# Reload of the residual input across the boundary between prompt attention and the merge stage, with its completion semaphore

A Trainium2 kernel in raw Bass, reviewed for correctness before it was run.

## The reference

~~~python
import math
import jax
import jax.numpy as jnp
from jax import lax
import numpy as np
D_MODEL = 1024
BATCH = 1
SEQ = 1024
DEPTH = 1
DEC_BATCH = 8
DEC_SEQ = 1
PAST_LEN = 2048
PAGE_SIZE = 128
N_HEADS = 8
KV_HEADS = 2
HEADS_PER_GROUP = N_HEADS // KV_HEADS
HEAD_DIM = 64
Q_DIM = N_HEADS * HEAD_DIM
KV_DIM = KV_HEADS * HEAD_DIM
CMP_LEN = 32
CMP_STRIDE = 16
CMP_HID = 2 * HEAD_DIM
SEL_LEN = 64
N_SEL_BLOCKS = 16
WINDOW = 512
Q_BLOCK = 128
GM_GROUPS = 4
GM_CHUNK = 128
GM_DIM = D_MODEL // 2
GM_GROUP_DIM = GM_DIM // GM_GROUPS
D_FF = -(-8 * D_MODEL // (3 * 256)) * 256
PLE_DIM = 256
N_BUCKETS = 32
MAX_DISTANCE = 128
EPS = 1e-6
NEG_INF = -1e30
FORCE_SCORE = 1e6
IN_DIM = Q_DIM + 6 * KV_DIM + 3 * N_HEADS + 2 * GM_DIM + 2 * D_MODEL
kernel_name = 'nsa_gmlp_parallel_hybrid_step'
def rms_norm(x, g):
    xf = x.astype(jnp.float32)
    y = xf * lax.rsqrt(jnp.mean(xf * xf, axis=-1, keepdims=True) + EPS)
    return (y * g.astype(jnp.float32)).astype(x.dtype)
def layer_norm(x, g, b):
    xf = x.astype(jnp.float32)
    mu = jnp.mean(xf, axis=-1, keepdims=True)
    var = jnp.mean(jnp.square(xf - mu), axis=-1, keepdims=True)
    y = (xf - mu) * lax.rsqrt(var + EPS)
    return (y * g.astype(jnp.float32) + b.astype(jnp.float32)).astype(x.dtype)
def t5_bucket(dist):
    dist = jnp.maximum(dist, 0)
    max_exact = N_BUCKETS // 2
    ratio = jnp.log(jnp.maximum(dist, 1).astype(jnp.float32) / max_exact) / math.log(MAX_DISTANCE / max_exact)
    large = jnp.minimum(max_exact + (ratio * (N_BUCKETS - max_exact)).astype(jnp.int32), N_BUCKETS - 1)
    return jnp.where(dist < max_exact, dist, large)
def rel_bias_heads(rel_bias, dist):
    b = rel_bias[t5_bucket(dist)].astype(jnp.float32)
    return b.reshape(dist.shape + (KV_HEADS, HEADS_PER_GROUP)).transpose(2, 3, 0, 1)
def masked_softmax(s, mask):
    p = jax.nn.softmax(jnp.where(mask, s, NEG_INF), axis=-1)
    return jnp.where(mask, p, 0.0)
def compress_rows(rows, pe, w1, w2):
    bsz, t = rows.shape[:2]
    n_sub = CMP_LEN // CMP_STRIDE
    nc = (t - CMP_LEN) // CMP_STRIDE + 1
    ns = nc + n_sub - 1
    sub = rows[:, :ns * CMP_STRIDE].reshape(bsz, ns, CMP_STRIDE, KV_HEADS, HEAD_DIM)
    sub = sub.transpose(0, 1, 3, 2, 4).reshape(bsz, ns, KV_HEADS, CMP_STRIDE * HEAD_DIM)
    w1s = w1.reshape(n_sub, CMP_STRIDE * HEAD_DIM, CMP_HID)
    pre = pe.reshape(-1) @ w1
    for j in range(n_sub):
        pre = pre + sub[:, j:j + nc] @ w1s[j]
    return jax.nn.silu(pre) @ w2
def compress_kv(rows, comp_w):
    pe_k, w1_k, w2_k, pe_v, w1_v, w2_v = comp_w
    kc = compress_rows(rows[:, :, 0], pe_k, w1_k, w2_k)
    vc = compress_rows(rows[:, :, 1], pe_v, w1_v, w2_v)
    cend = jnp.arange(kc.shape[1]) * CMP_STRIDE + CMP_LEN - 1
    return kc, vc, cend
def selection_blocks(rows):
    bsz, t = rows.shape[:2]
    nsel = -(-t // SEL_LEN)
    rows = jnp.pad(rows, ((0, 0), (0, nsel * SEL_LEN - t), (0, 0), (0, 0), (0, 0)))
    blk = rows.reshape(bsz, nsel, SEL_LEN, 2, KV_HEADS, HEAD_DIM).transpose(3, 0, 4, 1, 2, 5)
    return blk[0], blk[1]
def nsa_attend(q, qpos, kc, vc, cend, ks_blk, vs_blk, kw, vw, wpos, gate, rel_bias):
    bsz, nq = q.shape[:2]
    nsel = ks_blk.shape[2]
    scale = HEAD_DIM ** -0.5
    s_c = jnp.einsum('bqghd,bngd->bghqn', q, kc).astype(jnp.float32) * scale
    s_c = s_c + rel_bias_heads(rel_bias, qpos[:, None] - cend[None, :])
    p_c = masked_softmax(s_c, cend[None, :] <= qpos[:, None])
    o_c = jnp.einsum('bghqn,bngd->bqghd', p_c.astype(vc.dtype), vc)
    ci = jnp.arange(kc.shape[1])[:, None] * CMP_STRIDE
    sj = jnp.arange(nsel)[None, :] * SEL_LEN
    overlap = ((ci <= sj + SEL_LEN - 1) & (ci + CMP_LEN - 1 >= sj)).astype(jnp.float32)
    imp = jnp.einsum('bghqn,nj->bgqj', p_c, overlap)
    blk = jnp.arange(nsel)[None, :]
    qblk = (qpos // SEL_LEN)[:, None]
    forced = (blk == 0) | (blk == qblk) | (blk == qblk - 1)
    score = jnp.where(forced, FORCE_SCORE, jnp.where(blk <= qblk, imp, -FORCE_SCORE))
    _, idx = lax.top_k(score, min(N_SEL_BLOCKS, nsel))
    bi = jnp.arange(bsz)[:, None, None, None]
    gi = jnp.arange(KV_HEADS)[None, :, None, None]
    k_sel = ks_blk[bi, gi, idx]
    v_sel = vs_blk[bi, gi, idx]
    tpos = idx[..., None] * SEL_LEN + jnp.arange(SEL_LEN)
    qp = qpos[None, None, :, None, None]
    tbl = rel_bias.reshape(N_BUCKETS, KV_HEADS, HEADS_PER_GROUP)
    b_s = tbl[t5_bucket(qp - tpos), gi[..., None]].astype(jnp.float32)
    s_s = jnp.einsum('bqghd,bgqkld->bghqkl', q, k_sel).astype(jnp.float32) * scale
    s_s = s_s + b_s.transpose(0, 1, 5, 2, 3, 4)
    nk = idx.shape[-1] * SEL_LEN
    p_s = masked_softmax(s_s.reshape(bsz, KV_HEADS, HEADS_PER_GROUP, nq, nk),
                         (tpos <= qp).reshape(bsz, KV_HEADS, 1, nq, nk))
    o_s = jnp.einsum('bghqm,bgqmd->bqghd', p_s.astype(v_sel.dtype),
                     v_sel.reshape(bsz, KV_HEADS, nq, nk, HEAD_DIM))
    dw = qpos[:, None] - wpos[None, :]
    s_w = jnp.einsum('bqghd,bkgd->bghqk', q, kw).astype(jnp.float32) * scale
    s_w = s_w + rel_bias_heads(rel_bias, dw)
    p_w = masked_softmax(s_w, (dw >= 0) & (dw <= WINDOW) & (wpos[None, :] >= 0))
    o_w = jnp.einsum('bghqk,bkgd->bqghd', p_w.astype(vw.dtype), vw)
    g = jax.nn.sigmoid(gate.astype(jnp.float32))
    o = g[..., 0:1] * o_c + g[..., 1:2] * o_s + g[..., 2:3] * o_w
    return o.astype(q.dtype).reshape(bsz, nq, Q_DIM)
def nsa_prompt(q, gate, cmp, slc, win, comp_w, rel_bias):
    bsz, seq = q.shape[:2]
    kc, vc, cend = compress_kv(cmp, comp_w)
    ks_blk, vs_blk = selection_blocks(slc)
    win_pad = jnp.pad(win, ((0, 0), (WINDOW, 0), (0, 0), (0, 0), (0, 0)))
    n_qb = seq // Q_BLOCK
    q_b = q.reshape((bsz, n_qb, Q_BLOCK) + q.shape[2:]).swapaxes(0, 1)
    g_b = gate.reshape((bsz, n_qb, Q_BLOCK) + gate.shape[2:]).swapaxes(0, 1)
    def one_block(args):
        q_blk, g_blk, b = args
        start = b * Q_BLOCK
        qpos = start + jnp.arange(Q_BLOCK)
        kv_w = lax.dynamic_slice_in_dim(win_pad, start, WINDOW + Q_BLOCK, axis=1)
        wpos = start - WINDOW + jnp.arange(WINDOW + Q_BLOCK)
        return nsa_attend(q_blk, qpos, kc, vc, cend, ks_blk, vs_blk,
                          kv_w[:, :, 0], kv_w[:, :, 1], wpos, g_blk, rel_bias)
    o = lax.map(one_block, (q_b, g_b, jnp.arange(n_qb)))
    o = o.swapaxes(0, 1).reshape(bsz, seq, Q_DIM)
    return o, win[:, seq - min(WINDOW, seq):]
def nsa_sample(q, gate, cmp_new, slc_new, win_new, cache_cmp, cache_slc, win_buf, page_table, comp_w, rel_bias):
    bsz, nq = q.shape[:2]
    past_len = page_table.shape[1] * PAGE_SIZE
    def gather_past(cache):
        return cache[page_table].reshape(bsz, past_len, 2, KV_HEADS, HEAD_DIM)
    cmp_all = jnp.concatenate([gather_past(cache_cmp), cmp_new], axis=1)
    slc_all = jnp.concatenate([gather_past(cache_slc), slc_new], axis=1)
    win_all = jnp.concatenate([win_buf, win_new], axis=1)
    w_buf = win_buf.shape[1]
    qpos = past_len + jnp.arange(nq)
    wpos = past_len - w_buf + jnp.arange(w_buf + nq)
    kc, vc, cend = compress_kv(cmp_all, comp_w)
    ks_blk, vs_blk = selection_blocks(slc_all)
    o = nsa_attend(q, qpos, kc, vc, cend, ks_blk, vs_blk,
                   win_all[:, :, 0], win_all[:, :, 1], wpos, gate, rel_bias)
    return o, win_all[:, nq:]
def chunk_spatial_mix(v, w_s, b_s):
    bsz, t = v.shape[:2]
    nch = -(-t // GM_CHUNK)
    vp = jnp.pad(v, ((0, 0), (0, nch * GM_CHUNK - t), (0, 0)))
    vp = vp.reshape(bsz, nch, GM_CHUNK, GM_GROUPS, GM_GROUP_DIM)
    w = w_s * jnp.tril(jnp.ones((GM_CHUNK, GM_CHUNK), w_s.dtype))
    s = jnp.einsum('gts,bcsgd->bctgd', w, vp) + b_s.T[None, None, :, :, None]
    return s.reshape(bsz, nch * GM_CHUNK, GM_DIM)[:, :t]
def trunk_layer(x, ple, attend, ln_mix_pre, w_in, gm_ln_g, gm_ln_b, gm_ws, gm_bs,
                w_branch_nsa, w_branch_gm, w_out, ln_mix_post, ln_ffn_pre, w_ffn_gate,
                w_ffn_up, w_ffn_down, ln_ffn_post, w_ple, w_ple_gate, ln_ple_post):
    bsz, t, _ = x.shape
    h = rms_norm(x, ln_mix_pre)
    z = h @ w_in
    sizes = [Q_DIM, 2 * KV_DIM, 2 * KV_DIM, 2 * KV_DIM, 3 * N_HEADS, 2 * GM_DIM, 2 * D_MODEL]
    q, cmp, slc, win, gate, uv, mg = jnp.split(z, np.cumsum(sizes)[:-1].tolist(), axis=-1)
    q = q.reshape(bsz, t, KV_HEADS, HEADS_PER_GROUP, HEAD_DIM)
    gate = gate.reshape(bsz, t, KV_HEADS, HEADS_PER_GROUP, 3)
    cmp = cmp.reshape(bsz, t, 2, KV_HEADS, HEAD_DIM)
    slc = slc.reshape(bsz, t, 2, KV_HEADS, HEAD_DIM)
    win = win.reshape(bsz, t, 2, KV_HEADS, HEAD_DIM)
    o_nsa, win_state = attend(q, gate, cmp, slc, win)
    u, v = jnp.split(jax.nn.gelu(uv), 2, axis=-1)
    v = layer_norm(v, gm_ln_g, gm_ln_b)
    o_gm = u * chunk_spatial_mix(v, gm_ws, gm_bs)
    g_a, g_b = jnp.split(jax.nn.sigmoid(mg), 2, axis=-1)
    mixed = (g_a * (o_nsa @ w_branch_nsa) + g_b * (o_gm @ w_branch_gm)) @ w_out
    x = x + rms_norm(mixed, ln_mix_post)
    h2 = rms_norm(x, ln_ffn_pre)
    f = (jax.nn.silu(h2 @ w_ffn_gate) * (h2 @ w_ffn_up)) @ w_ffn_down
    x = x + rms_norm(f, ln_ffn_post)
    e = ple @ w_ple
    x = x + rms_norm(jax.nn.sigmoid(x @ w_ple_gate) * e, ln_ple_post)
    return x, cmp, slc, win_state, v
def setup_inputs(seed: int = 0) -> dict:
    key = jax.random.key(seed)
    keys = iter(jax.random.split(key, 48))
    def nrm(shape, scale):
        return jax.random.normal(next(keys), shape, jnp.float32) * scale
    def gain(shape):
        return 1.0 + nrm(shape, 0.05)
    n_pages = PAST_LEN // PAGE_SIZE
    n_pool = (DEC_BATCH * n_pages * 5) // 4
    w_buf = min(WINDOW, PAST_LEN)
    x_prompt = nrm((BATCH, SEQ, D_MODEL), 1.0)
    x_sample = nrm((DEC_BATCH, DEC_SEQ, D_MODEL), 1.0)
    cache_cmp_kv = nrm((DEPTH, n_pool, PAGE_SIZE, 2, KV_HEADS, HEAD_DIM), 1.0)
    cache_slc_kv = nrm((DEPTH, n_pool, PAGE_SIZE, 2, KV_HEADS, HEAD_DIM), 1.0)
    state_win_kv = nrm((DEPTH, DEC_BATCH, w_buf, 2, KV_HEADS, HEAD_DIM), 1.0)
    perm = jax.random.permutation(next(keys), n_pool)
    page_table = perm[:DEC_BATCH * n_pages].reshape(DEC_BATCH, n_pages).astype(jnp.int32)
    p_prompt = nrm((DEPTH, BATCH, SEQ, PLE_DIM), 1.0)
    p_sample = nrm((DEPTH, DEC_BATCH, DEC_SEQ, PLE_DIM), 1.0)
    return {
        'x_prompt': x_prompt,
        'x_sample': x_sample,
        'cache_cmp_kv': cache_cmp_kv,
        'cache_slc_kv': cache_slc_kv,
        'state_win_kv': state_win_kv,
        'page_table': page_table,
        'p_prompt': p_prompt,
        'p_sample': p_sample,
        'rel_bias': nrm((N_BUCKETS, N_HEADS), 0.5),
        'ln_mix_pre': gain((DEPTH, D_MODEL)),
        'w_in': nrm((DEPTH, D_MODEL, IN_DIM), D_MODEL ** -0.5),
        'cmp_pe_k': nrm((DEPTH, CMP_LEN, HEAD_DIM), 0.1),
        'cmp_w1_k': nrm((DEPTH, CMP_LEN * HEAD_DIM, CMP_HID), (CMP_LEN * HEAD_DIM) ** -0.5),
        'cmp_w2_k': nrm((DEPTH, CMP_HID, HEAD_DIM), CMP_HID ** -0.5),
        'cmp_pe_v': nrm((DEPTH, CMP_LEN, HEAD_DIM), 0.1),
        'cmp_w1_v': nrm((DEPTH, CMP_LEN * HEAD_DIM, CMP_HID), (CMP_LEN * HEAD_DIM) ** -0.5),
        'cmp_w2_v': nrm((DEPTH, CMP_HID, HEAD_DIM), CMP_HID ** -0.5),
        'gm_ln_g': gain((DEPTH, GM_DIM)),
        'gm_ln_b': nrm((DEPTH, GM_DIM), 0.02),
        'gm_ws': nrm((DEPTH, GM_GROUPS, GM_CHUNK, GM_CHUNK), GM_CHUNK ** -0.5),
        'gm_bs': gain((DEPTH, GM_GROUPS, GM_CHUNK)),
        'w_branch_nsa': nrm((DEPTH, Q_DIM, D_MODEL), Q_DIM ** -0.5),
        'w_branch_gm': nrm((DEPTH, GM_DIM, D_MODEL), GM_DIM ** -0.5),
        'w_out': nrm((DEPTH, D_MODEL, D_MODEL), D_MODEL ** -0.5),
        'ln_mix_post': gain((DEPTH, D_MODEL)),
        'ln_ffn_pre': gain((DEPTH, D_MODEL)),
        'w_ffn_gate': nrm((DEPTH, D_MODEL, D_FF), D_MODEL ** -0.5),
        'w_ffn_up': nrm((DEPTH, D_MODEL, D_FF), D_MODEL ** -0.5),
        'w_ffn_down': nrm((DEPTH, D_FF, D_MODEL), D_FF ** -0.5),
        'ln_ffn_post': gain((DEPTH, D_MODEL)),
        'w_ple': nrm((DEPTH, PLE_DIM, D_MODEL), PLE_DIM ** -0.5),
        'w_ple_gate': nrm((DEPTH, D_MODEL, D_MODEL), D_MODEL ** -0.5),
        'ln_ple_post': gain((DEPTH, D_MODEL)),
    }
def reference(x_prompt, x_sample, cache_cmp_kv, cache_slc_kv, state_win_kv, page_table,
              p_prompt, p_sample, rel_bias, ln_mix_pre, w_in, cmp_pe_k, cmp_w1_k, cmp_w2_k,
              cmp_pe_v, cmp_w1_v, cmp_w2_v, gm_ln_g, gm_ln_b, gm_ws, gm_bs, w_branch_nsa,
              w_branch_gm, w_out, ln_mix_post, ln_ffn_pre, w_ffn_gate, w_ffn_up, w_ffn_down,
              ln_ffn_post, w_ple, w_ple_gate, ln_ple_post):
    xp = x_prompt
    xs = x_sample
    pc, ps, pw, sc, ss, sw, sv = [], [], [], [], [], [], []
    for i in range(DEPTH):
        comp_w = (cmp_pe_k[i], cmp_w1_k[i], cmp_w2_k[i], cmp_pe_v[i], cmp_w1_v[i], cmp_w2_v[i])
        layer_w = (ln_mix_pre[i], w_in[i], gm_ln_g[i], gm_ln_b[i], gm_ws[i], gm_bs[i],
                   w_branch_nsa[i], w_branch_gm[i], w_out[i], ln_mix_post[i], ln_ffn_pre[i],
                   w_ffn_gate[i], w_ffn_up[i], w_ffn_down[i], ln_ffn_post[i], w_ple[i],
                   w_ple_gate[i], ln_ple_post[i])
        def attend_prompt(q, gate, cmp, slc, win, comp_w=comp_w):
            return nsa_prompt(q, gate, cmp, slc, win, comp_w, rel_bias)
        def attend_sample(q, gate, cmp, slc, win, comp_w=comp_w, i=i):
            return nsa_sample(q, gate, cmp, slc, win, cache_cmp_kv[i], cache_slc_kv[i],
                              state_win_kv[i], page_table, comp_w, rel_bias)
        xp, c_p, s_p, w_p, _ = trunk_layer(xp, p_prompt[i], attend_prompt, *layer_w)
        xs, c_s, s_s, w_s, v_s = trunk_layer(xs, p_sample[i], attend_sample, *layer_w)
        pc.append(c_p)
        ps.append(s_p)
        pw.append(w_p)
        sc.append(c_s)
        ss.append(s_s)
        sw.append(w_s)
        sv.append(v_s)
    return (xp, xs, jnp.stack(pc), jnp.stack(ps), jnp.stack(pw), jnp.stack(sc), jnp.stack(ss), jnp.stack(sw), jnp.stack(sv))
_drawn_inputs = setup_inputs
def setup_inputs(seed=0):
    import zlib
    import numpy as np
    out = dict(_drawn_inputs(seed))
    spreads = {}
    factors = {'cmp_pe_k': 27.781, 'gm_ln_b': 3.001}
    for name, (base, spread) in spreads.items():
        noise = np.random.default_rng([zlib.crc32(name.encode()), seed]).standard_normal(out[name].shape)
        drawn = base * np.exp(spread * noise) if base else spread * noise
        out[name] = jnp.asarray(drawn.astype(out[name].dtype))
    for name, factor in factors.items():
        out[name] = (out[name] * factor).astype(out[name].dtype)
    return out
~~~

## The kernel before

This version passed the check below.

Parts that the change does not touch are left out, as marked.

~~~python
import itertools
from contextlib import ExitStack
import concourse.bass as bass
from concourse import mybir
F32 = mybir.dt.float32
F32R = mybir.dt.float32r
I32 = mybir.dt.int32
ALU = mybir.AluOpType
ACT = mybir.ActivationFunctionType
AX = mybir.AxisListType.X
P = 128
D = 1024
T = 1024
B = 8
N = T + B
NT = 3
NW = N // NT
DC = D // P
TT = T // P
FFN_PARTS = (6, 6, 5, 5)
FP = max(FFN_PARTS)
KV = 768
H = 8
HD = 64
NCP = 63
NCS = 127
NSEL = 33
TOPK = 16
EPS = 1e-6
NEG = -1e30
FORCE = 1e6
Q0, KV0, GATE0, U0, V0, GA0, GB0 = 0, 512, 1280, 1304, 1816, 2328, 3352
GM = 512
OH_CMP, OH_SELF, OH_WIN = 0, NCS, NCS + B
OH_SLC = OH_WIN + 512
OH_ALL = OH_SLC + 2048
def tokens(ap):
    return ap.rearrange("p (n w) -> p n w", n=NT)
def chunks(ap, n):
    return ap.rearrange("p (c t) -> p c t", c=n)
class Core:
    pass
class Stage:
    def __init__(self, k, name):
        self.k, self.name, self.stack, self.mine = k, name, ExitStack(), []
    def __enter__(self):
        self.stack.__enter__()
        return self
    def sems(self, names):
        new = [self.k.nc.alloc_semaphore(f"{self.name}_{n}") for n in names.split()]
        self.mine += new
        return new
    def psum(self, what, shape):
        return self.stack.enter_context(self.k.nc.psum_tensor(f"{self.name}_{what}", shape, F32))
    def block(self):
        return self.stack.enter_context(self.k.nc.Block())
    def __exit__(self, *a):
        self.stack.__exit__(*a)
        self.k.used += self.mine
def build(nc, g, out, scratch, kept):
    with ExitStack() as ctx:
        k = Core()
        k.nc, k.g, k.out, k.scratch, k.kept = nc, g, out, scratch, kept
        def sb(name, shape, dt=F32):
            return ctx.enter_context(nc.sbuf_tensor(name, shape, dt))
        base = -(-nc.sbuf_base // 32) * 32
        sizes = {"X": DC * N, "H": DC * N, "Z": 21360, "W": 2048, "CW": 4096, "E": 5632}
        sb("slab", [P, sum(sizes.values()) + 8])
        start, at = {}, base
        for n, words in sizes.items():
            start[n] = at
            at += 4 * words
        def place(name, region, shape, dt=F32, skip=0):
            return nc.alloc_sbuf_tensor_at(name, shape, dt, offset=start[region] + 4 * skip)
        k.X = place("X", "X", [P, DC, N])
        k.HL = place("HL", "X", [P, DC, N], F32R)
        k.Hr = place("Hr", "H", [P, DC * N])
        k.HH = place("HH", "H", [P, DC, N], F32R)
        k.Z = place("Z", "Z", [P, 21360])
        k.AH = place("AH", "Z", [P, FP, N], F32R)
        k.AL = place("AL", "Z", [P, FP, N], F32R, FP * N)
        k.XL = place("XL", "Z", [P, DC, N], F32R)
        k.W = place("W", "W", [P, 2, DC, P])
        k.CW = place("CW", "CW", [P, 4096])
        k.WS = place("WS", "CW", [P, 2, 2, DC, P], F32R)
        k.E = place("E", "E", [P, 5632])
        k.WB = place("WB", "E", [P, 2, 4, P], F32R, 4 * N)
        k.BH = place("BH", "Z", [P, 4, N], F32R, 8 * N)
        k.OGL = place("OGL", "Z", [P, 4, N], F32R, 13104)
        k.ONL = place("ONL", "Z", [P, 4, N], F32R, 17232)
        k.first_in = ctx.enter_context(nc.semaphore("first_in"))
        k.R1 = sb("R1", [P, N])
        k.ident = sb("ident", [P, P])
        k.ones = sb("ones", [P, P])
        k.gains = sb("gains", [P, 5, DC])
        k.gtok = sb("gtok", [P, TT, 24])
        k.gfm = sb("gfm", [24, B])
        k.sel = sb("sel", [P, 496])
        k.sel_in = ctx.enter_context(nc.semaphore("sel_in"))
        k.pid = sb("pid", [P, B], I32)
        k.relb = sb("relb", [33, H])
        k.tiny = sb("tiny", [P, 16])
        k.tiny2 = sb("tiny2", [P, 8])
        k.KCS = sb("KCS", [P, 3, HD], F32R)
        k.KH = place("KH", "W", [P, 2, 2, T], F32R)
        k.KL = place("KL", "W", [P, 2, T], F32R, 4096)
        k.QT = place("QT", "H", [P, 2, 2, 2, P], F32R, 7168)
        k.QZ = sb("QZ", [P, 2, 2, 2, P], F32R)
        k.kvtok = k.Z[:, 0:9 * KV].rearrange("p (t f) -> p t f", f=KV)
        o = 9 * KV
        k.Q = chunks(k.Z[:, o:o + 4 * N], 4)
        k.KT3 = chunks(k.Z[:, o + 3 * N:o + 6 * N], 3)
        o += 4 * N
        k.KT = chunks(k.Z[:, o:o + 2 * N], 2)
        o += 2 * N
        k.OG = chunks(k.Z[:, o:o + 4 * N], 4)
        o += 4 * N
        k.ON = chunks(k.Z[:, o:o + 4 * N], 4)
        k.ONr = k.Z[:, o:o + 4 * N]
        k.XA = chunks(k.Z[:, o - 4 * N:o + 4 * N], 8)
        k.MT = chunks(k.Z[:, 0:8 * N], 8)
        k.MX = chunks(k.Z[:, 8 * N:16 * N], 8)
        k.F = chunks(k.Z[:, 2 * FP * N:(2 * FP + 8) * N], 8)
        k.sq = chunks(k.E[:, 2 * N:4 * N], 2)
        k.ssq = k.E[:, 4 * N:5 * N]
        k.wfull = [ctx.enter_context(nc.semaphore(f"weights_full_{i}")) for i in range(2)]
        k.wcount = [0, 0]
        k.vtok = k.E[:, 0:9 * GM].rearrange("p (t f) -> p t f", f=GM)
        k.KC = k.E[:, 0:9 * P].rearrange("p (b n) -> p b n", b=9)
        k.VC = k.E[:, 9 * P:18 * P].rearrange("p (b n) -> p b n", b=9)
        k.cmp_past = [k.ONr[:, 0:4096], k.Hr[:, 0:4096]]
        k.w1 = k.CW[:].rearrange("p (kv c m) -> p kv c m", kv=2, c=16)
        k.cmp_gathered = [ctx.enter_context(nc.semaphore(f"cmp_gathered_{i}")) for i in range(2)]
        k.w1_in = ctx.enter_context(nc.semaphore("w1_in"))
        k.kv_stored = ctx.enter_context(nc.semaphore("kv_stored"))
        xr = k.X[:].rearrange("p c t -> p (c t)")
        k.past = [x[:, 4096 * i:4096 * (i + 1)] for x in (xr, k.Hr) for i in range(2)]
        k.gathered = [ctx.enter_context(nc.semaphore(f"gathered_{i}")) for i in range(4)]
        k.NB = k.E[:, 2304:4352].rearrange("p (h j) -> p h j", h=H)
        k.BC = k.E[:, 4352:5304].rearrange("p (h m) -> p h m", h=H)
        k.WM = sb("WM", [P, P])
        k.att_in = ctx.enter_context(nc.semaphore("att_in"))
        k.rows_stored = ctx.enter_context(nc.semaphore("rows_stored"))
        k.prompt_in = ctx.enter_context(nc.semaphore("prompt_in"))
        k.used = []
        load_x(k)
        project(k)
        compress(k)
        forget_semaphores(k)
        sample_attention(k)
        prompt_attention(k)
        forget_semaphores(k)
        merge(k)
        out_projection(k)
        ffn(k)
        ple(k)
        store_y(k)
def load_x(k):
    nc, g = k.nc, k.g
    with Stage(k, "load") as st:
        xtok = k.Z[:, 0:9 * D].rearrange("p (t f) -> p t f", f=D)
        ps = st.psum("ps", [P, 3, 1024])
        tb = st.psum("tb", [P, 2, 512])
        x_in = st.sems(" ".join(f"x_in_{t}" for t in range(9)))
        gains_turned, gains_out, near_in, repeated, row_done, row_out, pid_done, eye_in, const_in, ones_set, transposed, copied_even, copied_odd, rel_in, rel_sub, pid_in, pid_mul, squared = st.sems(
            "gains_turned gains_out near_in repeated row_done row_out pid_done eye_in const_in ones_set transposed copied_even copied_odd rel_in rel_sub pid_in pid_mul squared")
        SQ = [k.Hr[:, D * t:D * (t + 1)] for t in range(TT)] + [k.E[:, 0:D]]
        w = g["w_in"]
        pages = k.sel[0:16, 0:B].bitcast(I32)
        sixteenth = k.sel[:, B:B + 1].bitcast(I32)
        far = k.sel[0:32, 16:16 + H]
        pages_f, sixteenth_f = k.sel[0:16, 24:24 + B], k.sel[:, 32:33]
        spread = k.sel[0:16, 40:168].rearrange("p (i s) -> p i s", i=16)
        RB = k.sel[0:33, 168:296]
        rows = k.Z[0:40, 9600:9728]
        row = k.Z[:, 9216:9600]
        copied = (copied_even, copied_odd)
        ohn = k.CW[0:33, 0:384]
        block = st.block()
        @block.sync
        def _(sp):
            sp.dma_start(k.ident[:], g["eye"]).then_inc(eye_in, 16)
            for t in range(TT):
# ... lines 184 to 292 left out
def norm_stage(k, name, src, residual=None, onto=None, spill=False, known=False):
    nc = k.nc
    with Stage(k, name) as st:
# ... lines 296 to 306 left out
        def _(sp):
            if spill:
                sp.dma_start(k.kept, k.X[:].rearrange("p c t -> p (c t)")).then_inc(spilled, 16)
                sp.wait_ge(spilled, 16)
        @block.scalar
# ... lines 312 to 451 left out
def project(k):
    nc, g, out, w = k.nc, k.g, k.out, k.g["w_in"]
    NG = 4
    with Stage(k, "proj") as st:
# ... lines 456 to 496 left out
        def _(sp):
            sp.dma_start(k.kept, k.Z[:, 13104:21360]).then_inc(spilled, 16)
            for j, (kind, i) in enumerate(tiles):
                if j < 2:
# ... lines 501 to 787 left out
def compress(k):
    nc, g = k.nc, k.g
    with Stage(k, "cmp") as st:
# ... lines 791 to 795 left out
        G = [x.rearrange("p (r f) -> p r f", r=16) for x in k.cmp_past]
        PR = [k.E[:, 2048 * i:2048 * (i + 1)] for i in range(2)]
        RG = [k.W[:].rearrange("p a c m -> p (a c m)")[:, 0:2048], k.E[:, 2816:4864]]
        TR = k.Hr[:, 4096:8192].rearrange("p (kv c g n) -> p kv c g n", kv=2, c=8, g=2)
# ... lines 800 to 944 left out
def sample_attention(k):
    nc, g = k.nc, k.g
    R = B * H
    with Stage(k, "smp") as st:
# ... lines 949 to 957 left out
        G = [x.rearrange("p (r f) -> p r f", r=16) for x in k.past]
        GW = k.CW[:].rearrange("p (j r f) -> p j r f", j=4, r=4)
# ... lines 960 to 967 left out
        QM = e[:, 0:256].rearrange("p (b x) -> p b x", b=B)
        LG = e[0:24, 256:512].rearrange("p (b x) -> p b x", b=B)
        SPREAD = e[0:64, 512:768].rearrange("p (b x) -> p b x", b=B)
        SAMPLE = e[0:B, 768:1024].rearrange("p (b x) -> p b x", b=B)
        RBP = e[0:33, 1024:1152].rearrange("p (j x) -> p j x", j=4)
        PCT = e[0:NCS, 1152:1216]
        on = [k.ONr[:, N * i:N * i + 1024] for i in range(4)]
        PA, PB, PW = on[0], on[1], on[2][:, 0:512]
        VR = on[2][:, 512:1024].rearrange("p (i v f) -> p i v f", i=2, v=2)
        PT = on[3][:, 0:640].rearrange("p (c j h) -> p c j h", c=20, j=4)
        GP4 = on[3][0:64, 640:896].rearrange("p (q m) -> p q m", q=4)
        MASK = on[3][:, 640:896].rearrange("p (i n) -> p i n", i=2)
        OH = on[3][:, 896:1024]
# ... lines 981 to 989 left out
        LGR = on[1][0:24, 528:592]
# ... lines 991 to 1347 left out
                    nc.vector.tensor_tensor(k.KL[g1_], k.KT[g1_, :, 0:T], k.KH[g1_, 1].bitcast(F32), ALU.subtract).then_inc(keys_lo1, 1)
                dve.wait_ge(new_out, 1)
                dve.wait_ge(pv_done, i + 1)
                a, b_ = VR[:, i, 0, :], VR[:, i, 1, :]
                nc.vector.scalar_tensor_tensor(out=a, in0=a, scalar=lay[:, 2:3], in1=misc[:, 0:P], op0=ALU.mult, op1=ALU.add).then_inc(o_part, 1)
                nc.vector.scalar_tensor_tensor(out=b_, in0=b_, scalar=lay[:, 5:6], in1=misc[:, P:2 * P], op0=ALU.mult, op1=ALU.add).then_inc(o_part, 1)
                nc.vector.tensor_scalar(OH, misc[:, 2 * P:3 * P], gates[:, i, 0:1], None, ALU.mult).then_inc(o_part, 1)
                dve.wait_ge(o_part, 5 * i + 3)
                nc.vector.scalar_tensor_tensor(out=OH, in0=a, scalar=F[:, 0:1], in1=OH, op0=ALU.mult, op1=ALU.add).then_inc(o_part, 1)
                dve.wait_ge(o_part, 5 * i + 4)
                nc.vector.scalar_tensor_tensor(out=OH, in0=b_, scalar=F[:, 1:2], in1=OH, op0=ALU.mult, op1=ALU.add).then_inc(o_part, 1)
                dve.wait_ge(o_turned, i + 1)
                for gr in range(2):
                    h0 = slice(gr * HD, (gr + 1) * HD)
                    nc.vector.tensor_copy(k.ON[h0, :, T + 4 * i:T + 4 * i + 4],
                                          misc[h0, 0:P].rearrange("p (j x) -> p x j", j=4)[:, 4 * gr:4 * gr + 4, :]).then_inc(o_done, 1)
                if i == 0:
                    attention_constants()
            dve.wait_ge(keys_lo1, 1)
            dve.wait_ge(cmp_set, 7)
            dve.wait_ge(edge, 2)
            dve.wait_ge(o_done, 4)
            dve.wait_ge(gates_out, 2)
            dve.wait_ge(group_out, 1)
def prompt_attention(k):
    nc = k.nc
    S = 8 * TT
    with Stage(k, "att") as st:
        sS = st.psum("slc", [P, 1024])
        sW = st.psum("win", [P, 1024])
        tp = st.psum("tp", [P, 3, 512])
        op = st.psum("op", [P, 512])
        q_hi, q_ready, scored_s, scored_w, biased, neg_s, neg_w, exp_s, exp_w, factor_s, factor_w, p_ready, pt_done, act_copied, dve_copied, pv_done, o_copied, cleared, x_back = st.sems(
            "q_hi q_ready scored_s scored_w biased neg_s neg_w exp_s exp_w factor_s factor_w p_ready pt_done act_copied dve_copied pv_done o_copied cleared x_back")
        xr = k.X[:].rearrange("p c t -> p (c t)")
        PR = [k.Hr[:, 0:1792], k.Hr[:, 1792:3584], xr[:, 5920:7712]]
        flat = [xr[:, 4128:5920], k.Hr[:, 3584:5376], k.Hr[:, 5376:7168]]
        QT = k.QT
        small = k.tiny
        nm = [small[:, 0:3], small[:, 3:6]]
        l = [small[:, 6:9], small[:, 9:12], small[:, 12:15]]
        li = [k.tiny2[:, 0:3], k.tiny2[:, 3:6]]
        lo = [k.tiny2[:, 6:7], k.tiny2[:, 7:8]]
        plan, ng, g0, copier = [], [], [], []
        counts = {"act": 0, "dve": 0}
        for small in range(TT // 2):
            for c, t, gr in itertools.product(range(4), (small, TT - 1 - small), range(2)):
                    wb = list(range(max(0, t - 4), t + 1))
                    plan.append((t, c, gr, wb))
                    g0.append(len(copier))
                    ng.append(-(-(t + 1 + len(wb) + 1) // 4))
                    for q in range(ng[-1]):
                        who = "dve" if q == ng[-1] - 1 else "act"
                        counts[who] += 1
                        copier.append((who, counts[who]))
        copied = {"act": act_copied, "dve": dve_copied}
        S0 = [512 * gr if t < 4 else 0 for t, c, gr, wb in plan]
        W0 = [512 * gr if t < 3 else 0 for t, c, gr, wb in plan]
        CMP = [W0[s] + (448 if plan[s][0] < 3 else 640) for s in range(S)]
        def blocks(s):
            t, c, gr, wb = plan[s]
            return [P * j for j in range(t + 1)] + [1024 + P * j for j in range(len(wb))] + [1664]
        def turned(s, j):
            if s % 4 < 3:
                return flat[s % 4][:, j * P:(j + 1) * P]
            return k.kvtok[:, j % 8, (j // 8) * P:(j // 8 + 1) * P]
        def turned_group(s, q, m):
            if s % 4 < 3:
                return flat[s % 4][:, 512 * q:512 * q + m * P].rearrange("p (j n) -> p j n", n=P)
            return k.kvtok[:, 4 * (q % 2):4 * (q % 2) + m, P * (q // 2):P * (q // 2 + 1)]
        def evacuate(s, q):
            m = min(4, len(blocks(s)) - 4 * q)
            bank = (g0[s] + q) % 3
            return turned_group(s, q, m), tp[:, bank, 0:m * P].rearrange("p (j n) -> p j n", n=P)
        block = st.block()
        @block.sync
        def _(sp):
            sp.dma_start(xr[:, 0:4 * N], k.kept[:, 0:4 * N]).then_inc(x_back, 16)
            sp.dma_start(k.kvtok[:, 0:8, 256:384], weight(k.g["w_in"], GB0)).then_inc(k.first_in, 16)
            sp.dma_start(k.kvtok[:, 0:4, 512:640], weight(k.g["w_branch_gm"], 0)).then_inc(k.first_in, 16)
            sp.wait_ge(k.first_in, 32)
            sp.wait_ge(pv_done, S // 2 - 1)
            sp.dma_start(xr[:, 4 * N:5 * N], k.kept[:, 4 * N:5 * N]).then_inc(x_back, 16)
            sp.wait_ge(pt_done, g0[S - 1])
            sp.dma_start(xr[:, 5 * N:8 * N], k.kept[:, 5 * N:8 * N]).then_inc(x_back, 16)
            sp.wait_ge(x_back, 48)
        @block.tensor
        def _(pe):
            def queries(s):
                _, c, gr, _ = plan[s]
                return k.QT[:, (s // 4) % 2, (s // 2) % 2, gr, :], k.QZ[:, (s // 4) % 2, (s // 2) % 2, gr, :]
            def selected_scores(s):
                t, c, gr, wb = plan[s]
                q, q_own = queries(s)
                if s % 4 == 0:
                    pe.wait_ge(q_ready, 4 * (s // 4) + 4)
                free = s - 1 if S0[s] else s
                if free > 0:
                    pe.wait_ge(exp_s, free)
                w = (t + 1) * P
                for a in range(0, w, 512):
                    e = min(w, a + 512)
                    o = sS[:, S0[s] + a:S0[s] + e]
                    nc.tensor.matmul(o, q, k.KH[:, gr, 0, a:e], start=True, stop=False)
                    last = nc.tensor.matmul(o, q_own, k.KL[:, 0, a:e], start=False, stop=True)
                last.then_inc(scored_s, 1)
            def window_scores(s):
                t, c, gr, wb = plan[s]
                q, q_own = queries(s)
                free = s - 1 if W0[s] else s
                if free > 0:
                    pe.wait_ge(exp_w, free)
                w, k0 = len(wb) * P, wb[0] * P
                for a in range(0, w, 512):
                    e = min(w, a + 512)
                    o = sW[:, W0[s] + a:W0[s] + e]
                    nc.tensor.matmul(o, q, k.KH[:, gr, 1, k0 + a:k0 + e], start=True, stop=False)
                    nc.tensor.matmul(o, q_own, k.KL[:, 1, k0 + a:k0 + e], start=False, stop=True)
                o = sW[:, CMP[s]:CMP[s] + HD]
                nc.tensor.matmul(o, q, k.KCS[:, gr, :], start=True, stop=False)
                nc.tensor.matmul(o, q_own, k.KCS[:, 2, :], start=False, stop=True).then_inc(scored_w, 1)
            def turns(s):
                t, c, gr, wb = plan[s]
                cols = blocks(s)
                for q in range(ng[s]):
                    g = g0[s] + q
                    need = 1 + (4 * q + 3 > t) + (4 * q + 3 > t + len(wb))
                    pe.wait_ge(p_ready, 3 * s + need)
                    if g >= 3:
                        who, n = copier[g - 3]
                        pe.wait_ge(copied[who], n)
                    for j, a in enumerate(cols[4 * q:4 * q + 4]):
                        last = nc.tensor.transpose(tp[:, g % 3, j * P:(j + 1) * P], PR[s % 3][:, a:a + P], k.ident[:])
                    last.then_inc(pt_done, 1)
            def products(p, half):
                t, c, _, wb = plan[2 * p]
                keys = [(b, 384) for b in range(t + 1)] + [(b, 640) for b in wb]
                n = len(keys) + 1
                span = range(0, n // 2) if half == 0 else range(n // 2, n)
                for q in range(span[0] // 4, span[-1] // 4 + 1):
                    who, m = copier[g0[2 * p + 1] + q]
                    pe.wait_ge(copied[who], m)
                if half == 0 and p:
                    pe.wait_ge(o_copied, p)
                for j, gr in [(j, gr) for j in span for gr in range(2)]:
                    o = op[gr * HD:(gr + 1) * HD, 0:P]
                    if j < n - 1:
                        b, f = keys[j]
                        last = nc.tensor.matmul(o, k.kvtok[:, b, f + gr * HD:f + (gr + 1) * HD], turned(2 * p + gr, j),
                                                start=(j == 0), stop=False)
                    else:
                        last = nc.tensor.matmul(o, k.VC[:, 8, gr * HD:(gr + 1) * HD], turned(2 * p + gr, j),
                                                start=False, stop=True)
                if half == 1:
                    last.then_inc(pv_done, 1)
            pe.wait_ge(cleared, 4)
            for s in range(S + 4):
                if s < S:
                    selected_scores(s)
                if 2 <= s < S + 2:
                    turns(s - 2)
                if s < S:
                    window_scores(s)
                if s >= 4:
                    products(s // 2 - 2, s % 2)
        @block.scalar
        def _(act):
            def selected_exps(s):
                t, c, gr, wb = plan[s]
                if s >= 3:
# ... lines 1518 to 1660 left out
def merge(k):
    nc, g, w = k.nc, k.g, k.g["w_in"]
    with Stage(k, "merge") as st:
# ... lines 1664 to 1666 left out
        SA = chunks(k.E[:, 0:2 * N], 2)
        TM = chunks(k.E[:, 2 * N:4 * N], 2)
        h = GainSplit(k, st, 0, k.X)
        base = list(k.wcount)
        k.wcount[0] += 16 * 16
        k.wcount[1] += 7 * 16 + 8 * 32
        nsa = g["w_branch_nsa"].rearrange("(gr c d) m -> gr d c m", gr=2, d=HD)
        raw = (k.ON, k.OG)
        low = (k.ONL, k.OGL)
        tiles = [(j, m) for j in (1, 0) for m in range(8)]
        first_gate, first_branch = k.kvtok[:, 0:8, 256:384], k.kvtok[:, 0:4, 512:640]
        block = st.block()
        @block.sync
        def _(sp):
            for u, (j, m) in enumerate(tiles):
                if u == 0:
                    continue
                if u > 1:
                    sp.wait_ge(split_done, u)
                sp.dma_start(k.W[:, 0, 0:8, :], weight(w, m * P + (GA0, GB0)[j])).then_inc(k.wfull[0], 16)
                if u > 1:
                    sp.wait_ge(bw_done, u)
                if j == 0:
                    for gr in range(2):
                        sp.dma_start(k.W[gr * HD:(gr + 1) * HD, 1, 0:4, :], nsa[gr][:, :, m * P:(m + 1) * P]).then_inc(k.wfull[1], 16)
                else:
                    sp.dma_start(k.W[:, 1, 0:4, :], weight(g["w_branch_gm"], m * P)).then_inc(k.wfull[1], 16)
            sp.wait_ge(split_done, 16)
            sp.dma_start(k.W[:, 0, 0:8, :], weight(g["w_out"], 0)).then_inc(k.wfull[0], 16)
        @block.tensor
        def _(pe):
            for u, (j, m) in enumerate(tiles):
                if u == 0:
                    pe.wait_ge(split_half, 1)
                    split_tile(k, acc, 0, 0, k.HH, k.HL, 4, more=True, wait=(pe, h.lo_done))
                    pe.wait_ge(split_done, 1)
                    split_tile(k, acc, 0, 0, k.HH, k.HL, DC, first=4, wait=(pe, h.lo_done)).then_inc(gates_done, 1)
                else:
                    pe.wait_ge(split_done, u + 1)
                    pe.wait_ge(scaled, u)
                    split_tile(k, acc, 0, u % 2, k.HH, k.HL, DC).then_inc(gates_done, 1)
                pe.wait_ge(bw_done, u + 1)
                if u:
                    pe.wait_ge(gated, u)
                for c in range(4):
                    if m == 0:
                        pe.wait_ge(b_lo, 4 * (1 - j) + c + 1)
                    for part, src in ((0, k.BH), (0, low[j]), (1, k.BH)):
                        for n in range(NT):
                            last = nc.tensor.matmul(acc[:, 1, n, 0:NW], k.WB[:, part, c, :], src[:, c, n * NW:(n + 1) * NW],
                                                    start=(c == 0 and part == 0 and src is k.BH), stop=(c == 3 and part == 1))
                last.then_inc(branch_done, 1)
        @block.gpsimd
        def _(pool):
            pool.wait_ge(k.first_in, 32)
            for b in range(2):
                c = slice(4 * b, 4 * b + 4)
                nc.gpsimd.tensor_copy(k.WS[:, 0, 0, c, :], first_gate[:, c, :]).then_inc(hi_done, 1)
                pool.wait_ge(hi_done, b + 1)
                nc.gpsimd.tensor_tensor(k.WS[:, 0, 1, c, :], first_gate[:, c, :], k.WS[:, 0, 0, c, :].bitcast(F32),
                                        ALU.subtract).then_inc(split_half if b == 0 else split_done, 1)
            branch = [0]
            for u, (j, m) in enumerate(tiles):
                if u:
                    pool.wait_ge(k.wfull[0], base[0] + 16 * u)
                    if u >= 2:
                        pool.wait_ge(gates_done, u - 1)
                    split_weights(k, pool, 0, u % 2, DC, hi_done, u + 1, split_done)
                    branch[0] += 32 if j == 0 else 16
                    pool.wait_ge(k.wfull[1], base[1] + branch[0])
                    pool.wait_ge(branch_done, u)
                wb = k.W[:, 1, 0:4, :] if u else first_branch
                nc.gpsimd.tensor_copy(k.WB[:, 0], wb).then_inc(bw_hi, 1)
                pool.wait_ge(bw_hi, u + 1)
                nc.gpsimd.tensor_tensor(k.WB[:, 1], wb, k.WB[:, 0].bitcast(F32), ALU.subtract).then_inc(bw_done, 1)
            pool.wait_ge(k.wfull[0], base[0] + 16 * 16)
            pool.wait_ge(gates_done, 15)
            split_weights(k, pool, 0, 0, DC, hi_done, 17, split_done)
        @block.scalar
        def _(act):
            def high(j):
                for c in range(4):
                    nc.scalar.activation(k.BH[:, c, :], raw[j][:, c, :], ACT.Copy).then_inc(b_hi, 1)
            for c in range(DC):
                h.scalar(act, c)
            high(1)
            for u, (j, m) in enumerate(tiles):
                if u == 8:
                    act.wait_ge(branch_done, 8)
                    high(0)
                act.wait_ge(scaled, u + 1)
                nc.scalar.activation(SA[:, u % 2, :], SA[:, u % 2, :], ACT.Sigmoid).then_inc(sig, 1)
        @block.vector
        def _(dve):
            def lows(j):
                for c in range(4):
                    dve.wait_ge(b_hi, 4 * (1 - j) + c + 1)
                    nc.vector.tensor_tensor(low[j][:, c, :], raw[j][:, c, :], k.BH[:, c, :].bitcast(F32), ALU.subtract).then_inc(b_lo, 1)
            for c in range(DC):
                h.vector(dve, c)
            lows(1)
            for u, (j, m) in enumerate(tiles):
                dve.wait_ge(gates_done, u + 1)
                if u >= 2:
                    dve.wait_ge(gated, u - 1)
                nc.vector.tensor_tensor(tokens(SA[:, u % 2, :]), acc[:, 0, :, 0:NW], tokens(k.R1[:]), ALU.mult).then_inc(scaled, 1)
                if u == 8:
                    lows(0)
                dve.wait_ge(sig, u + 1)
                dve.wait_ge(branch_done, u + 1)
                if j == 1:
                    nc.vector.tensor_tensor(tokens(k.MT[:, m, :]), tokens(SA[:, u % 2, :]), acc[:, 1, :, 0:NW], ALU.mult).then_inc(gated, 1)
                else:
                    if m >= 2:
                        dve.wait_ge(merged, m - 1)
                    nc.vector.tensor_tensor(tokens(TM[:, u % 2, :]), tokens(SA[:, u % 2, :]), acc[:, 1, :, 0:NW], ALU.mult).then_inc(gated, 1)
                    dve.wait_ge(gated, u + 1)
                    nc.vector.tensor_tensor(k.MT[:, m, :], k.MT[:, m, :], TM[:, u % 2, :], ALU.add).then_inc(merged, 1)
            dve.wait_ge(merged, 8)
def one(ap, m):
    return tokens(ap[:, bass.ds(m, 1), :].rearrange("p a t -> p (a t)"))
def out_projection(k):
    nc, g = k.nc, k.g
    with Stage(k, "out") as st:
        acc = st.psum("acc", [P, 2, NT, 512])
        mm_done, acc_free, hi_done, split_done, m_hi, m_lo, x_back = st.sems(
            "mm_done acc_free hi_done split_done m_hi m_lo x_back")
        squares = SquareSum(k, st)
        base = list(k.wcount)
        k.wcount[0] += 3 * 16
        k.wcount[1] += 4 * 16
        block = st.block()
        @block.sync
        def _(sp):
            for m in range(1, 8):
                if m >= 3:
                    sp.wait_ge(split_done, m - 2)
                sp.dma_start(k.W[:, m % 2, :, :], weight(g["w_out"], m * P)).then_inc(k.wfull[m % 2], 16)
            sp.wait_ge(m_lo, DC)
            sp.dma_start(k.Z[:, 0:DC * N], k.kept).then_inc(x_back, 16)
            sp.wait_ge(x_back, 16)
        @block.gpsimd
        def _(pool):
            for m in range(1, 8):
                pool.wait_ge(k.wfull[m % 2], base[m % 2] + 16 * ((m + 1) // 2 if m % 2 else m // 2))
                if m >= 2:
                    pool.wait_ge(mm_done, m - 1)
                split_weights(k, pool, m % 2, m % 2, DC, hi_done, m - 1, split_done)
        @block.tensor
        def _(pe):
            for m in range(8):
                if m:
                    pe.wait_ge(split_done, m)
                if m >= 2:
                    pe.wait_ge(acc_free, m - 1)
                split_tile(k, acc, m % 2, m % 2, k.HH, k.HL, DC, wait=(pe, m_lo) if m == 0 else None).then_inc(mm_done, 1)
        @block.scalar
        def _(act):
            for c in range(DC):
                nc.scalar.activation(k.HH[:, c, :], k.MT[:, c, :], ACT.Copy).then_inc(m_hi, 1)
            for m in range(8):
                act.wait_ge(mm_done, m + 1)
                squares.square(act, acc[:, m % 2, :, 0:NW], m, m % 2)
                nc.scalar.activation(tokens(k.MX[:, m, :]), acc[:, m % 2, :, 0:NW], ACT.Copy).then_inc(acc_free, 1)
            act.wait_ge(acc_free, 8)
        @block.vector
        def _(dve):
            for c in range(DC):
                dve.wait_ge(m_hi, c + 1)
                nc.vector.tensor_tensor(k.HL[:, c, :], k.MT[:, c, :], k.HH[:, c, :].bitcast(F32), ALU.subtract).then_inc(m_lo, 1)
            squares.start(dve)
            for m in range(8):
                squares.add(dve, m, m % 2)
            dve.wait_ge(squares.summed, DC + 2)
def ffn(k):
    nc, g = k.nc, k.g
    with Stage(k, "ffn") as st:
        acc = st.psum("acc", [P, 2, NT, 512])
        aux = st.psum("aux", [P, 2, 512])
        gate_done, up_done, silu_done, gated, down_done, acc_free, hi_done, split_done, slot_ok, a_hi, a_lo, x_back, scaled, rescaled, spread, mixed, x_new, squared2, summed2, r_copied, spilled, zeroed = st.sems(
            "gate_done up_done silu_done gated down_done acc_free hi_done split_done slot_ok a_hi a_lo x_back scaled rescaled spread mixed x_new squared2 summed2 r_copied spilled zeroed")
        done = (gate_done, up_done)
        free = (scaled, gated)
        SL = k.E[:, 0:N]
        GU = k.E[:, N:2 * N]
# ... lines 1852 to 1865 left out
        def _(sp):
# ... lines 1867 to 1876 left out
            sp.wait_ge(up_done, sum(FFN_PARTS) + 1)
            sp.dma_start(k.X[:].rearrange("p c t -> p (c t)"), k.kept).then_inc(x_back, 16)
            sp.wait_ge(x_back, 16)
        @block.gpsimd
        def _(pool):
# ... lines 1882 to 1956 left out
        def _(act):
# ... lines 1958 to 1960 left out
            for c in range(DC):
# ... lines 1962 to 1965 left out
                nc.scalar.activation(k.sq[:, c % 2, :], k.MT[:, c, :], ACT.Square).then_inc(squared2, 1)
            act.dma_start(k.kept, k.Z[:, 0:DC * N]).then_inc(spilled, 16)
            roots[1].scalar(act)
            act.wait_ge(spread, 2)
# ... lines 1970 to 2036 left out
def ple(k):
    nc, g = k.nc, k.g
    with Stage(k, "ple") as st:
# ... lines 2040 to 2045 left out
        SA = k.E[:, 0:N]
# ... lines 2047 to 2229 left out
_VIEWS = {
# ... lines 2231 to 2239 left out
_OUTS = [
# ... lines 2241 to 2246 left out
def kernel(**inputs):
# ... lines 2248 to 2255 left out
    for n, a in data.items():
        arrays[f"in_{n}"] = a
        g[n] = nc.dram_tensor(f"in_{n}", a.shape, _mybir.dt.from_np(a.dtype), kind="ExternalInput").ap()
    for n, shape, _ in _OUTS:
        out[n] = nc.dram_tensor(f"out_{n}", shape, _mybir.dt.float32, kind="ExternalOutput").ap()
    scratch = nc.dram_tensor("bias_rows", (8, 128 * 384), _mybir.dt.float32, kind="Internal").ap()
    kept = nc.dram_tensor("kept_x", (128, 8 * 1032), _mybir.dt.float32, kind="Internal").ap()
    build(nc, g, out, scratch, kept)
    r = _run(nc, [arrays], core_ids=[0])
    return tuple(_np.asarray(r.results[0][f"out_{n}"]).reshape(full) for n, _, full in _OUTS)
~~~

## The change

Prompt attention borrows the X region for probabilities and turned tiles, then reloads X from the DRAM copy `kept` in three pieces. The last piece, chunks 5 to 7, can only start once the last transposes have read its bytes, so the stage used to end by waiting for it. The change gives that piece a semaphore of its own, `k.x_last`, that outlives the stage. The merge stage's scalar and vector engines wait for it just before chunk 5, so chunks 0 to 4 can be split while the load is still in flight.

~~~diff
--- before.py
+++ after.py
@@ -95,8 +95,9 @@
         k.gains = sb("gains", [P, 5, DC])
         k.gtok = sb("gtok", [P, TT, 24])
         k.gfm = sb("gfm", [24, B])
         k.sel = sb("sel", [P, 496])
+        k.x_last = ctx.enter_context(nc.semaphore("x_last"))
         k.sel_in = ctx.enter_context(nc.semaphore("sel_in"))
         k.pid = sb("pid", [P, B], I32)
         k.relb = sb("relb", [33, H])
         k.tiny = sb("tiny", [P, 16])
@@ -1428,10 +1429,10 @@
             sp.wait_ge(k.first_in, 32)
             sp.wait_ge(pv_done, S // 2 - 1)
             sp.dma_start(xr[:, 4 * N:5 * N], k.kept[:, 4 * N:5 * N]).then_inc(x_back, 16)
             sp.wait_ge(pt_done, g0[S - 1])
-            sp.dma_start(xr[:, 5 * N:8 * N], k.kept[:, 5 * N:8 * N]).then_inc(x_back, 16)
-            sp.wait_ge(x_back, 48)
+            sp.dma_start(xr[:, 5 * N:8 * N], k.kept[:, 5 * N:8 * N]).then_inc(k.x_last, 16)
+            sp.wait_ge(x_back, 32)
         @block.tensor
         def _(pe):
             def queries(s):
                 _, c, gr, _ = plan[s]
@@ -1747,8 +1748,10 @@
             def high(j):
                 for c in range(4):
                     nc.scalar.activation(k.BH[:, c, :], raw[j][:, c, :], ACT.Copy).then_inc(b_hi, 1)
             for c in range(DC):
+                if c == 5:
+                    act.wait_ge(k.x_last, 16)
                 h.scalar(act, c)
             high(1)
             for u, (j, m) in enumerate(tiles):
                 if u == 8:
@@ -1762,8 +1765,10 @@
                 for c in range(4):
                     dve.wait_ge(b_hi, 4 * (1 - j) + c + 1)
                     nc.vector.tensor_tensor(low[j][:, c, :], raw[j][:, c, :], k.BH[:, c, :].bitcast(F32), ALU.subtract).then_inc(b_lo, 1)
             for c in range(DC):
+                if c == 5:
+                    dve.wait_ge(k.x_last, 16)
                 h.vector(dve, c)
             lows(1)
             for u, (j, m) in enumerate(tiles):
                 dve.wait_ge(gates_done, u + 1)
~~~

## The check

The check is the build for the chip, then a run in the instruction-level simulator with its race detector on. The run must end, and the outputs must be finite and agree with the reference within bounds. The ways it can end:

A. it passes
B. a data race: two accesses to the same memory (SBUF, PSUM or DRAM) that nothing orders, a PSUM bank conflict among them
C. a semaphore race: a wait that different increments can meet, or an increment or clear that is not ordered with a wait and can change what the wait sees
D. deadlock or hang: instructions wait on each other for ever, whether the build finds the cycle, the simulator stops, or the run times out
E. NaN or inf turns up in an output or on the way
F. wrong values: finite, but they differ from the reference by more than the check allows
G. a read of memory that was never written or still holds another tile's data, or an access out of bounds
H. the build refuses the kernel: no space, an operand or instruction that the hardware rules do not allow, or a check of the builder such as low-precision accumulation
I. the chip stops the program with an error

## The review, before the run

**Issue of the moved DMA.** It writes `xr[:, 5*N:8*N]`, columns 5160 to 8255. Two attention buffers overlap that range: `PR[2]` at 5920:7712 and the tail of `flat[0]` at 4128:5920.
- With S = 64, `PR[2]` is last used at s = 62. The DMA follows `sp.wait_ge(pt_done, g0[S - 1])`, which covers every transpose through s = 62.
- s = 63 uses `PR[0]`, which lies in `Hr`.
- `flat[0]` is last used at s = 60, which is pair 30. `sp.wait_ge(pv_done, S // 2 - 1)` waits for 31 pairs and stands earlier on the same queue.

These conditions are unchanged, so the start of the write is as safe as before.

**Count on `x_back`.** Two DMAs now increment it, 0:4N and 4N:5N, for 32 in total. `sp.wait_ge(x_back, 32)` needs both in full. Chunks 0 to 4 have therefore landed before SP leaves the block, and `x_back` is quiet when `forget_semaphores` runs. A left-out line of this stage that waits for 48 would hang. No shown engine other than SP waits on it, and none has a use for the restored X here.

**Life of `x_last`.** It comes from `ctx.enter_context(nc.semaphore("x_last"))`, not from `st.sems`. It is therefore never in `mine` or `k.used`, the list kept for `forget_semaphores`. All such long-lived semaphores are allocated before the first stage, so a clear over the stage semaphores should not touch it. One DMA adds 16 once, and both waits ask for 16. No second increment can satisfy them early. Merge's final `w_out` load already outlives its block on `k.wfull[0]`, so a DMA in flight past a block end is an existing pattern.

**Readers in merge.** `h = GainSplit(k, st, 0, k.X)` reads X. `HL` shares the X region, so the vector half writes over X in place.
- Both engines wait before c = 5, and chunk 5 starts at column 5N, exactly where the late DMA starts.
- The scalar wait orders its read of X after the load. The vector wait covers its read of X and its write of `HL`.
- The tensor engine's first tile reads `HL` through `wait=(pe, h.lo_done)`, chunk by chunk to the last, so it and the later tiles inherit the order.
- No other shown merge buffer lies in the X region. `SA`, `TM` and `WB` are in E; `MT`, `BH`, `ONL` and `OGL` are in Z; `WS` is in CW.

**DRAM `kept`.** The late load still reads it during merge. The next shown write is ffn's `act.dma_start(k.kept, ...)`, on an engine that has already waited for `x_last`. The `out_projection` access is only a read.

**Deadlock.** The load is issued before merge begins, and its conditions lie wholly inside attention. The new waits in merge depend on nothing that merge produces. Scalar reaches `high(1)` and vector reaches `lows(1)` later, but neither is needed for the DMA to land.

**Numerics and layout.** Data, slices and operation order are unchanged. One more semaphore should fit, though the counts of the left-out stages are not visible.

**Least trusted place.** The left-out body of `GainSplit` matters most. If `h.scalar` or `h.vector` touched chunk c + 1 ahead of time, the wait at c = 5 would be one trip late. The per-chunk calls, the per-chunk `lo_done` and the in-place `HL` all point to chunk c only. The left-out `forget_semaphores` comes second, if it cleared more than `k.used`.

Chances: A 91%, B 4%, C 1.5%, D 1.5%, E 0.3%, F 0.7%, G 0.3%, H 0.5%, I 0.2%.

Forecast: A.

## The result

The version passed the check. It also gave the right result on a Trainium2 chip.

## An earlier try

An earlier version of this change failed with a semaphore race:

~~~text
SemaphoreRace: Activation (I-11511) waits for semaphore $101 x_back >= 32, which can be met by SP (I-4601) (incremented it to 32) and also by SP (I-4603) (incremented it to 48): on hardware the wait may pass after either.
~~~

From that version to this one:

~~~diff
--- before.py
+++ after.py
@@ -90,19 +90,19 @@
         k.ONL = place("ONL", "Z", [P, 4, N], F32R, 17232)
         k.first_in = ctx.enter_context(nc.semaphore("first_in"))
         k.R1 = sb("R1", [P, N])
         k.ident = sb("ident", [P, P])
         k.ones = sb("ones", [P, P])
         k.gains = sb("gains", [P, 5, DC])
         k.gtok = sb("gtok", [P, TT, 24])
         k.gfm = sb("gfm", [24, B])
         k.sel = sb("sel", [P, 496])
-        k.x_back = ctx.enter_context(nc.semaphore("x_back"))
+        k.x_last = ctx.enter_context(nc.semaphore("x_last"))
         k.sel_in = ctx.enter_context(nc.semaphore("sel_in"))
         k.pid = sb("pid", [P, B], I32)
         k.relb = sb("relb", [33, H])
         k.tiny = sb("tiny", [P, 16])
         k.tiny2 = sb("tiny2", [P, 8])
         k.KCS = sb("KCS", [P, 3, HD], F32R)
         k.KH = place("KH", "W", [P, 2, 2, T], F32R)
         k.KL = place("KL", "W", [P, 2, T], F32R, 4096)
         k.QT = place("QT", "H", [P, 2, 2, 2, P], F32R, 7168)
@@ -1372,20 +1372,20 @@
             dve.wait_ge(group_out, 1)
 def prompt_attention(k):
     nc = k.nc
     S = 8 * TT
     with Stage(k, "att") as st:
         sS = st.psum("slc", [P, 1024])
         sW = st.psum("win", [P, 1024])
         tp = st.psum("tp", [P, 3, 512])
         op = st.psum("op", [P, 512])
-        q_hi, q_ready, scored_s, scored_w, biased, neg_s, neg_w, exp_s, exp_w, factor_s, factor_w, p_ready, pt_done, act_copied, dve_copied, pv_done, o_copied, cleared = st.sems(
-            "q_hi q_ready scored_s scored_w biased neg_s neg_w exp_s exp_w factor_s factor_w p_ready pt_done act_copied dve_copied pv_done o_copied cleared")
+        q_hi, q_ready, scored_s, scored_w, biased, neg_s, neg_w, exp_s, exp_w, factor_s, factor_w, p_ready, pt_done, act_copied, dve_copied, pv_done, o_copied, cleared, x_back = st.sems(
+            "q_hi q_ready scored_s scored_w biased neg_s neg_w exp_s exp_w factor_s factor_w p_ready pt_done act_copied dve_copied pv_done o_copied cleared x_back")
         xr = k.X[:].rearrange("p c t -> p (c t)")
         PR = [k.Hr[:, 0:1792], k.Hr[:, 1792:3584], xr[:, 5920:7712]]
         flat = [xr[:, 4128:5920], k.Hr[:, 3584:5376], k.Hr[:, 5376:7168]]
         QT = k.QT
         small = k.tiny
         nm = [small[:, 0:3], small[:, 3:6]]
         l = [small[:, 6:9], small[:, 9:12], small[:, 12:15]]
         li = [k.tiny2[:, 0:3], k.tiny2[:, 3:6]]
         lo = [k.tiny2[:, 6:7], k.tiny2[:, 7:8]]
@@ -1417,27 +1417,27 @@
                 return flat[s % 4][:, 512 * q:512 * q + m * P].rearrange("p (j n) -> p j n", n=P)
             return k.kvtok[:, 4 * (q % 2):4 * (q % 2) + m, P * (q // 2):P * (q // 2 + 1)]
         def evacuate(s, q):
             m = min(4, len(blocks(s)) - 4 * q)
             bank = (g0[s] + q) % 3
             return turned_group(s, q, m), tp[:, bank, 0:m * P].rearrange("p (j n) -> p j n", n=P)
         block = st.block()
         @block.sync
         def _(sp):
-            sp.dma_start(xr[:, 0:4 * N], k.kept[:, 0:4 * N]).then_inc(k.x_back, 16)
+            sp.dma_start(xr[:, 0:4 * N], k.kept[:, 0:4 * N]).then_inc(x_back, 16)
             sp.dma_start(k.kvtok[:, 0:8, 256:384], weight(k.g["w_in"], GB0)).then_inc(k.first_in, 16)
             sp.dma_start(k.kvtok[:, 0:4, 512:640], weight(k.g["w_branch_gm"], 0)).then_inc(k.first_in, 16)
             sp.wait_ge(k.first_in, 32)
             sp.wait_ge(pv_done, S // 2 - 1)
-            sp.dma_start(xr[:, 4 * N:5 * N], k.kept[:, 4 * N:5 * N]).then_inc(k.x_back, 16)
+            sp.dma_start(xr[:, 4 * N:5 * N], k.kept[:, 4 * N:5 * N]).then_inc(x_back, 16)
             sp.wait_ge(pt_done, g0[S - 1])
-            sp.dma_start(xr[:, 5 * N:8 * N], k.kept[:, 5 * N:8 * N]).then_inc(k.x_back, 16)
-            sp.wait_ge(k.x_back, 16)
+            sp.dma_start(xr[:, 5 * N:8 * N], k.kept[:, 5 * N:8 * N]).then_inc(k.x_last, 16)
+            sp.wait_ge(x_back, 32)
         @block.tensor
         def _(pe):
             def queries(s):
                 _, c, gr, _ = plan[s]
                 return k.QT[:, (s // 4) % 2, (s // 2) % 2, gr, :], k.QZ[:, (s // 4) % 2, (s // 2) % 2, gr, :]
             def selected_scores(s):
                 t, c, gr, wb = plan[s]
                 q, q_own = queries(s)
                 if s % 4 == 0:
@@ -1743,37 +1743,37 @@
             pool.wait_ge(k.wfull[0], base[0] + 16 * 16)
             pool.wait_ge(gates_done, 15)
             split_weights(k, pool, 0, 0, DC, hi_done, 17, split_done)
         @block.scalar
         def _(act):
             def high(j):
                 for c in range(4):
                     nc.scalar.activation(k.BH[:, c, :], raw[j][:, c, :], ACT.Copy).then_inc(b_hi, 1)
             for c in range(DC):
-                if c >= 4:
-                    act.wait_ge(k.x_back, 32 if c == 4 else 48)
+                if c == 5:
+                    act.wait_ge(k.x_last, 16)
                 h.scalar(act, c)
             high(1)
             for u, (j, m) in enumerate(tiles):
                 if u == 8:
                     act.wait_ge(branch_done, 8)
                     high(0)
                 act.wait_ge(scaled, u + 1)
                 nc.scalar.activation(SA[:, u % 2, :], SA[:, u % 2, :], ACT.Sigmoid).then_inc(sig, 1)
         @block.vector
         def _(dve):
             def lows(j):
                 for c in range(4):
                     dve.wait_ge(b_hi, 4 * (1 - j) + c + 1)
                     nc.vector.tensor_tensor(low[j][:, c, :], raw[j][:, c, :], k.BH[:, c, :].bitcast(F32), ALU.subtract).then_inc(b_lo, 1)
             for c in range(DC):
-                if c >= 4:
-                    dve.wait_ge(k.x_back, 32 if c == 4 else 48)
+                if c == 5:
+                    dve.wait_ge(k.x_last, 16)
                 h.vector(dve, c)
             lows(1)
             for u, (j, m) in enumerate(tiles):
                 dve.wait_ge(gates_done, u + 1)
                 if u >= 2:
                     dve.wait_ge(gated, u - 1)
                 nc.vector.tensor_tensor(tokens(SA[:, u % 2, :]), acc[:, 0, :, 0:NW], tokens(k.R1[:]), ALU.mult).then_inc(scaled, 1)
                 if u == 8:
                     lows(0)
~~~

## Which parts matter

Each of these was run through the same check:

- the change without its part at lines 1432 to 1433 (from `sp.dma_start(xr[:, 5 * N:8 * N], k.kept[:, 5 * N:8 * N]).then_inc(x_ba`) of the kernel before: deadlocked ("DeadlockException: Deadlock detected! / simulate(): machine quiescent with 54 timeline(s) still parked — deadlock: /   core 0 I-11356: parked on SemWait { wait: SyncWait { sync_type: semaphore, id: 117, ant_name: Some("merge_branch_done"), wait_mode: sem_ge_imm, wait_value: Some(1), wait_reg: None }, receive_overhead_ns: 35 }")
- the change without its part at lines 1751 to 1751 (from `h.scalar(act, c)`) of the kernel before: failed with a data race ("RaceCondition: Single-core race (core 0) / READ(X_49) without proper synchronization with prior op WRITE(X_49) that updates x_last to 16, but this READ only waited on x_last >= 0. The prior op is SDMA packets on HWDGE queue of SP (qSPDynamicHW) engines 0,1,2,3,4,5,6,7,8,9,10,11,12,13,14,15 (#100 on engine 0). / Prior Instruction I-4603 :  SP DMACopy wait:S[att_pt_done]>=173 out=[dt.float32@X_49_set+5160:[[8256, 128], [1, 3096]]] in=[dt.float32@kept_x_set+5160:[[8256, 128], [1, 3096]]] queue=qSPDynamicHW mode=Copy oob_is_err=True cce_op=AluOpType.bypass s")

## Why

**The late load and the bytes it overwrites.** The third DMA fills columns 5N to 8N of X, that is 5160 to 8255. It is issued after `sp.wait_ge(pt_done, g0[S - 1])`.
- A visit with t = 0 to 7 needs 1, 2, 2, 3, 3, 3, 4 and 4 groups of transposes, 22 in all, and each t occurs eight times. That makes 176 groups.
- The last visit, s = 63, has t = 4 and three groups, so the wait value is 173. The race message prints the same number: `S[att_pt_done]>=173`.
- At 173 every transpose up to s = 62 is done. s = 62 is the last user of `PR[2]`, the probability buffer in this range. s = 63 uses `PR[0]`, in `Hr`.
- `flat[0]` was last used at s = 60, which is pair 30. `sp.wait_ge(pv_done, S // 2 - 1)` asks for 31 pairs and comes earlier on the same queue.

**The late load and its reader.** The scalar engine now reaches merge while the load may still be in flight, so it needs `act.wait_ge(k.x_last, 16)` before chunk 5. The run without the scalar wait shows the slip. The detector reports a read of X against I-4603, whose output starts at `+5160` with 3096 columns, because the read "only waited on x_last >= 0". Since 5N = 5160, c = 5 is the first chunk that needs the wait.

**One semaphore, one meaning.** The earlier try counted all three loads on one `x_back` and had merge wait for 32 and then 48. It failed on the wait for 32. Both the increment to 32 (I-4601) and the increment to 48 (I-4603) could satisfy it, so 32 did not prove that chunk 4 was back.

The DMA page gives the hardware reason in the Trainium skill. The engines that carry one DMA raise its semaphore separately, so early completions of a later DMA can fill a count meant for an earlier one.

In the passing version `x_back` has two increments, and the only wait asks for their total, 32. `k.x_last` has one increment of 16, and both waits ask for 16. No intermediate count is tested.

**Increment and waits must move together.** In code order the load stands in attention, and the waits for `x_last` stand later, in merge. With the attention lines put back, the load increments `x_back` and nothing ever raises `x_last`.
- Scalar and vector then stop before chunk 5.
- The tensor engine takes its low parts through `wait=(pe, h.lo_done)`, so it should stop within its first tile and never raise `branch_done`.
- The run ended in a deadlock, with a wait on `merge_branch_done` for 1 among the parked ones. In code order that fits pool's `pool.wait_ge(branch_done, u)` at u = 1. It is not a cycle but a chain hanging on an increment that never comes.

**Lifetime.** `x_last` is entered on the build's own context and not through `st.sems`, so it is not put on `k.used`. `x_back` belongs to the stage, and SP waits for its full 32 before the block ends.

**What the evidence does not settle.** A version without only the vector wait was not run. `GainSplit` is left out, and its vector half may already follow the scalar half chunk by chunk, which would make that wait redundant. What `forget_semaphores` clears is also left out. How much time the overlap saves is not shown.

## On a chip

The simulator pass does not show how the late load's arrival compares with chunk 5 on silicon. Per the Trainium skill's DMA page only the full 16 proves that all the data landed, and the code asks for 16 on both engines. The stated result also includes a correct run on a Trainium2 chip; nothing shown covers repeated runs.

## The review in hindsight

The forecast was right. The deciding step was the count on the new semaphore: "One DMA adds 16 once, and both waits ask for 16. No second increment can satisfy them early." The earlier try failed on exactly this property, with a wait for 32 that either of two loads could meet.

The check that chunk 5 begins at 5N, "exactly where the late DMA starts", is borne out by the race message with its offset of 5160. The remark that the scalar wait orders its read of X after the load is confirmed by the run without it.

The overlap with `PR[2]` and `flat[0]` was worked out with the right visits and pairs. The deadlock paragraph examined whether the load could be held back by merge. It did not spell out that merge cannot finish without the moved increment, which the run with the attention lines put back shows, but that is no error in the argument. The doubts about `GainSplit` and `forget_semaphores` were about code not printed and were weighed as such. One supporting remark was wrong: pool's `pool.wait_ge(k.wfull[0], base[0] + 16 * 16)` counts merge's final `w_out` load, so that load does not outlive its block and is no precedent for the late load. The forecast did not rest on it.

## What to carry to other kernels

When a load is allowed to outlive its stage, give it a semaphore of its own, or wait only for the total of the loads that can be in flight together on a shared one, and have each engine that reads or overwrites the loaded bytes wait for that full count before the first chunk the load covers, unless another wait already orders it. Do not test intermediate totals on a semaphore that several DMAs in flight share: a later one can meet a count meant for an earlier one. Move the increment and its waits together, since a wait whose increment stayed on the old semaphore hangs what depends on it, and the parked wait that is reported can be far from the missing line.
